# A change to a kernel

A Trainium2 kernel in raw Bass. Each change is traced through the code before it is run; then its result is given, and at the end why.

## The inputs

From the reference program:

~~~python
D_MODEL = 1024
BATCH = 1
SEQ = 256
DEPTH = 4
GRID_W = 64
CTX_LEN = 256
N_MIXERS = 3
N_HEADS = 16
HEAD_DIM = D_MODEL // N_HEADS
WIN_H = 8
WIN_W = 16
CONV_W = 3
POOL_WINDOWS = (2, 4, 8, 16)
N_POOL_GROUPS = len(POOL_WINDOWS)
POOL_GC = D_MODEL // N_POOL_GROUPS
D_FF = ((8 * D_MODEL // 3 + 255) // 256) * 256
N_MOD = 6
EPS = 1e-6
N_LAYERS_A = (DEPTH + 2) // 3
N_LAYERS_B = (DEPTH + 1) // 3
N_LAYERS_C = DEPTH // 3
kernel_name = "hybrid_natten_shortconv_pool_dit"
_drawn_inputs = setup_inputs
def setup_inputs(seed: int = 0) -> dict:
    key = jax.random.key(seed)
    ks = jax.random.split(key, 20)
    D, F = D_MODEL, D_FF
    f32 = jnp.float32
    def nrm(k, shape, s):
        return jax.random.normal(k, shape, f32) * s
    return {
        "x": nrm(ks[0], (BATCH, SEQ, D), 1.0),
        "c": nrm(ks[1], (BATCH, D), 1.0),
        "ctx": nrm(ks[2], (BATCH, CTX_LEN, D), 1.0),
        "c_ctx": nrm(ks[3], (D,), 1.0),
        "adaln_w": nrm(ks[4], (DEPTH, D, N_MOD * D), 0.5 * D ** -0.5),
        "adaln_b": nrm(ks[5], (DEPTH, N_MOD * D), 0.02),
        "norm_mix_g": 1.0 + nrm(ks[6], (DEPTH, D), 0.05),
        "norm_ffn_g": 1.0 + nrm(ks[7], (DEPTH, D), 0.05),
        "ffn_w1": nrm(ks[8], (DEPTH, D, F), D ** -0.5),
        "ffn_w3": nrm(ks[9], (DEPTH, D, F), D ** -0.5),
        "ffn_w2": nrm(ks[10], (DEPTH, F, D), F ** -0.5),
        "na_w_qkv": nrm(ks[11], (N_LAYERS_A, D, 3 * D), D ** -0.5),
        "na_w_o": nrm(ks[12], (N_LAYERS_A, D, D), D ** -0.5),
        "na_rpb": nrm(ks[13], (N_LAYERS_A, N_HEADS, 2 * WIN_H - 1, 2 * WIN_W - 1), 0.2),
        "sc_w_in": nrm(ks[14], (N_LAYERS_B, D, 3 * D), D ** -0.5),
        "sc_conv_w": nrm(ks[15], (N_LAYERS_B, CONV_W, D), CONV_W ** -0.5),
        "sc_w_out": nrm(ks[16], (N_LAYERS_B, D, D), D ** -0.5),
        "pool_w": nrm(ks[17], (N_LAYERS_C, N_POOL_GROUPS, POOL_GC, POOL_GC), POOL_GC ** -0.5),
        "pool_scale": 1.0 + nrm(ks[18], (N_LAYERS_C, D), 0.1),
        "final_g": 1.0 + nrm(ks[19], (D,), 0.05),
    }
def setup_inputs(seed=0):
    import zlib
    import numpy as np
    out = dict(_drawn_inputs(seed))
    spreads = {}
    factors = {'na_rpb': 8.0}
    for name, (base, spread) in spreads.items():
        noise = np.random.default_rng([zlib.crc32(name.encode()), seed]).standard_normal(out[name].shape)
        drawn = base * np.exp(spread * noise) if base else spread * noise
        out[name] = __import__('jax').numpy.asarray(drawn.astype(out[name].dtype))
    for name, factor in factors.items():
        out[name] = (out[name] * factor).astype(out[name].dtype)
    return out
~~~

## The kernel

This version passes the check below. Parts that the changes do not touch are left out, as marked.

~~~python
from contextlib import ExitStack
from typing import NamedTuple
import numpy as np
import concourse.bass as bass
from concourse import mybir
F32 = mybir.dt.float32
F32R = mybir.dt.float32r
ALU = mybir.AluOpType
ACT = mybir.ActivationFunctionType
AXX = mybir.AxisListType.X
P = 128
EPS = 1e-6
GRID_W = 64
WIN_W = 16
CONV_W = 3
POOL_WINDOWS = (2, 4, 8, 16)
# ... lines 17 to 19 left out
AC = 512
PAD = 8
class Phase(NamedTuple):
# ... lines 23 to 33 left out
    chunk0: int = 0
# ... lines 35 to 40 left out
def iterate(eng, first, count, body):
    if count == 1:
        body(first)
    else:
        with eng.Fori(first, first + count) as i:
            body(i)
def plan(kt, ff_tiles, depth, n_tok, n_lat):
    phases = []
    counts = {"unit": 0, "ada": 0, "chunk": 0}
    groups = N_MOD * kt * P // AC
    def add(name, layer, units, slabs, tokens, ada_iters=0, ada_layer=0, ada_group=0, chunks=0, **kw):
        phases.append(Phase(name, layer, units, slabs, tokens, counts["unit"], ada_iters=ada_iters,
                            ada_layer=ada_layer, ada_group=ada_group, ada_unit0=counts["ada"],
                            chunk0=counts["chunk"], **kw))
        counts["unit"] += units
        counts["ada"] += 2 * ada_iters
        counts["chunk"] += chunks
    wide = kt * P // UC
    half = (ff_tiles // 2 + 1) // 2 * 2
    for layer in range(depth):
        kind = layer % 3
        last = layer == depth - 1
        tok = n_lat if last else n_tok
        own = 2 if layer == 0 else 0
        if kind == 0:
            add("q", layer, wide, kt, tok, fresh=True, ada_iters=own, ada_group=4)
            add("k", layer, wide, kt, n_tok, ada_iters=own, ada_group=6)
            add("v", layer, wide, kt, n_tok, ada_iters=own, ada_group=8)
            add("wo", layer, wide, kt, tok, ada_iters=own, ada_group=10)
        elif kind == 1:
            add("conv", layer, 2 * wide, kt, tok, fresh=True)
            add("gateb", layer, wide, kt, tok, chunks=wide)
            add("scout", layer, wide, kt, tok)
        else:
            add("pool", layer, len(POOL_WINDOWS), kt // len(POOL_WINDOWS), tok, chunks=wide)
        nxt = 0 if last else 1
# ... lines 77 to 79 left out
        add("up", layer, tiles[0], kt, tok, per[0], layer + 1, 0, tiles[0] // 2, fresh=True)
        add("down", layer, 2 * wide, tiles[0] // 2, tok, per[1], layer + 1, per[0])
        add("up", layer, tiles[1], kt, tok, per[2], layer + 1, per[0] + per[1], tiles[1] // 2,
            tile0=tiles[0])
        add("down", layer, 2 * wide, tiles[1] // 2, tok, tile0=tiles[0])
    return phases
def build(nc, x, c, ctx, c_ctx, adaln_w, adaln_b, norm_mix_g, norm_ffn_g, ffn_w1, ffn_w3, ffn_w2,
          na_w_qkv, na_w_o, na_rpb, sc_w_in, sc_conv_w, sc_w_out, pool_w, pool_scale, final_g, out):
    _, SEQ, D = x.shape
    CTX = ctx.shape[1]
    DEPTH = adaln_w.shape[0]
    FF = ffn_w1.shape[2]
    HEADS, DR, DC = na_rpb.shape[1:]
    KT = D // P
    TOK = SEQ + CTX
    ROWS = SEQ // GRID_W
    HD = D // HEADS
# ... lines 97 to 100 left out
    assert (SEQ, CTX, HD, DEPTH, DR // 2 + 1) == (256, 256, 64, 4, 8) and ROWS <= 8 and FF % UC == 0
    phases = plan(KT, FT, DEPTH, TOK, SEQ)
    following = dict(zip(range(len(phases)), phases[1:]))
    HALF = phases[[p.name for p in phases].index("up")].units
    place = [(nc.sbuf_base + 63) // 64 * 64]
    def at(name, shape, dt, offset):
        return nc.alloc_sbuf_tensor_at(name, [P] + shape, dt, offset=offset)
    def new(name, shape, dt=F32):
        t = at(name, shape, dt, place[0])
        place[0] += (int(np.prod(shape)) * 4 + 63) // 64 * 64
        return t
    xT = new("xT", [KT, TOK])
    hhi = new("hhi", [KT, TOK], F32R)
    hlo_at = place[0]
    hlo = new("hlo", [KT, TOK], F32R)
    raw = new("raw", [2, 8, UC])
    whi = new("whi", [2, 8, UC], F32R)
    wlo = new("wlo", [2, 8, UC], F32R)
    araw_at = place[0]
    araw = new("araw", [2, 4, AC])
    acc = new("acc", [2, AC])
    u_at = place[0]
    uhi = new("uhi", [HALF, TOK], F32R)
    ulo = new("ulo", [HALF, TOK], F32R)
    qT = at("qT", [KT, TOK], F32, u_at)
    kT = at("kT", [KT, TOK], F32, u_at + KT * TOK * 4)
    vt = at("vt", [TOK // P, D], F32, u_at + 2 * KT * TOK * 4)
    yhi = at("yhi", [KT, TOK], F32R, u_at)
# ... lines 129 to 136 stand in the diff
    apro = [at(f"apro{g}", [KT, AC], F32, u_at + g * KT * AC * 4) for g in range(PG - 1)]
    apro += [at(f"apro{PG - 1}", [KT, AC], F32, araw_at)]
    xtok = at("xtok", [TOK // P, D], F32, hlo_at)
    work_at = place[0]
    TR = 3
    gs = new("gs", [2, TOK])
    tb = new("tb", [2, TOK])
    sq = new("sq", [2, TOK])
    acc2 = new("acc2", [2, TOK])
    rstd = new("rstd", [TOK])
    tr = new("tr", [TR, TOK])
    prob = at("prob", [4, TOK], F32, work_at)
    ptsb = at("ptsb", [2, TOK], F32, work_at + 4 * TOK * 4)
    otok = at("otok", [TOK // P, P], F32, work_at + 6 * TOK * 4)
    stage = at("stage", [3, P], F32, work_at)
    arow = at("arow", [2, AC], F32, work_at + 2 * TOK * 4)
    braw = new("braw", [2, 2, ROWS * GRID_W])
    biasm = new("biasm", [2, 2, ROWS * GRID_W])
    ones = new("ones", [P])
# ... lines 156 to 162 stand in the diff
    moda = new("moda", [2, KT])
    pgate = new("pgate", [2, KT])
    epst = new("epst", [1])
    nmx = new("nmx", [8])
    mx = new("mx", [2, 8])
    rsum = new("rsum", [8])
    rinv = new("rinv", [8])
    assert place[0] <= nc.sbuf_usable_end, place[0]
    pair = [nc.alloc_psum_tensor(f"pair{p}", [P, 2, 512], F32) for p in range(2)]
    sbank = [pair[0][:, 0, :], pair[0][:, 1, :], pair[1][:, 0, :], pair[1][:, 1, :]]
    ptb = [nc.alloc_psum_tensor(f"ptb{p}", [P, 512], F32) for p in range(2)]
    adap = nc.alloc_psum_tensor("adap", [P, 512], F32)
    ssp = nc.alloc_psum_tensor("ssp", [P, 512], F32)
    obank = [adap, ssp]
    psP = [pair[p][:, :, :] for p in range(2)]
    V_B = 0
# ... lines 179 to 196 left out
    for src, col in small:
        r = 0
        while r < src.shape[0]:
            n = min(src.shape[0] - r, P - (col + r) % P)
            small_parts.append((src[r:r + n, :], (col + r) // P, (col + r) % P, n))
            r += n
    def sem(name):
        return nc.alloc_semaphore(name)
    raw_in = [sem("raw_in0"), sem("raw_in1")]
    ada_in = [sem("ada_in0"), sem("ada_in1")]
    hi_done, lo_done, pe_done = sem("hi_done"), sem("lo_done"), sem("pe_done")
    drained = [sem("drained0"), sem("drained1")]
    ada_ops, ada_reduced = sem("ada_ops"), sem("ada_reduced")
    gs_ready, tb_ready, uhi_done, u_done = sem("gs_ready"), sem("tb_ready"), sem("uhi_done"), sem("u_done")
    conv_ops = sem("conv_ops")
    xt_done, sq_done, acc_done, ss_done, sd_done = (sem("xt_done"), sem("sq_done"), sem("acc_done"),
                                                     sem("ss_done"), sem("sd_done"))
    t_done, hh_done, h_done = sem("t_done"), sem("hh_done"), sem("h_done")
    chain_s = sem("dve_chain")
    s_done, mx_done, nm_done, p_done = sem("s_done"), sem("mx_done"), sem("nm_done"), sem("p_done")
    tr_done, pt_done, pv_done, ri_done, o_done = (sem("tr_done"), sem("pt_done"), sem("pv_done"),
                                                  sem("ri_done"), sem("o_done"))
    ot_done, ot_hi, ot_free = sem("ot_done"), sem("ot_hi"), sem("ot_free")
    bias_in = [sem("bias_in0"), sem("bias_in1")]
    bias_ready = sem("bias_ready")
    small_in, x_in = sem("small_in"), [sem("x_in0"), sem("x_in1")]
    apro_in = [sem(f"apro_in{g}") for g in range(PG)]
    arow_done, arow_out = sem("arow_done"), sem("arow_out")
# ... lines 225 to 231 stand in the diff
    ATT = [layer for layer in range(DEPTH) if layer % 3 == 0]
    JOBS = {layer: (2 * SEQ // P if layer == DEPTH - 1 else 2 * TOK // P) for layer in ATT}
    JBASE = {layer: sum(KT * JOBS[m] for m in ATT if m < layer) for layer in ATT}
    def job(layer, idx):
        per = JOBS[layer] // 2
        return idx // per, idx % per
    def width(qt):
        return TOK if qt < SEQ // P else CTX
    def finals(ph):
        return ph.name in ("wo", "scout", "pool") or (ph.name == "down" and ph.tile0 > 0)
    def norm_of(ph):
        return 2 * ph.layer + (2 if ph.name == "down" else 1)
    def pair_base(r):
        return (KT // 2) * (r - 1)
    def h_base(r):
# ... lines 247 to 249 left out
    def cols(s):
        return slice(s * SEQ, (s + 1) * SEQ)
# ... lines 252 to 254 left out
    def weight_src(ph, i, par):
        att = ph.layer // 3
        u = i * 2 + par
        rows = "(k p) n -> p k n"
        if ph.name in "qkv":
            return na_w_qkv[att].rearrange(rows, p=P)[:, :, bass.ds(u * UC + "qkv".index(ph.name) * D, UC)]
        if ph.name == "wo":
            return na_w_o[att].rearrange(rows, p=P)[:, :, bass.ds(u * UC, UC)]
        if ph.name == "conv":
            return sc_w_in[0].rearrange(rows, p=P)[:, :, bass.ds(i * UC + (1 + par) * D, UC)]
        if ph.name == "gateb":
            return sc_w_in[0].rearrange(rows, p=P)[:, :, bass.ds(u * UC, UC)]
        if ph.name == "scout":
            return sc_w_out[0].rearrange(rows, p=P)[:, :, bass.ds(u * UC, UC)]
        if ph.name == "pool":
            return pool_w[0, u].rearrange(rows, p=P)
        if ph.name == "up":
            w = (ffn_w1, ffn_w3)[par][ph.layer]
# ... lines 273 to 278 stand in the diff
            def load(ph, i, par):
                n = i * 2 + (ph.unit0 + par)
                if not (isinstance(i, int) and n < 2):
                    sp.wait_ge(lo_done, n - 1)
                sp.dma_start(raw[:, par, 0:ph.slabs, :], weight_src(ph, i, par)).then_inc(raw_in[par], 16)
            def load_ada(ph, i, par):
                a = i * 2 + (ph.ada_unit0 + par)
                if not (isinstance(i, int) and a < 2):
                    sp.wait_ge(ada_ops, a * 8 - 8)
                elif a < 2:
                    sp.wait_ge(apro_done, PG)
                sp.dma_start(araw[:, par, :, :], ada_src(ph.ada_layer, i + ph.ada_group, par))\
                    .then_inc(ada_in[par], 16)
            x_v = x[0].rearrange("(t p) d -> p t d", p=P)
            ctx_v = ctx[0].rearrange("(t p) d -> p t d", p=P)
            ts = SEQ // P
            sp.dma_start(xtok[:, 0:ts, :], x_v).then_inc(x_in[0], 16)
            sp.dma_start(xtok[:, ts:TOK // P, :], ctx_v).then_inc(x_in[1], 16)
            sp.wait_ge(small_in, 16 * len(small_parts))
            for g in range(PG):
                src = adaln_w[0].rearrange("(k p) n -> p k n", p=P)[:, :, g * AC:(g + 1) * AC]
                sp.dma_start(apro[g][:, :, :], src).then_inc(apro_in[g], 16)
            load(phases[0], 0, 0)
            load(phases[0], 0, 1)
            def biases(layer):
                a = ATT.index(layer)
                for h in range(HEADS):
                    if a or h >= 2:
                        sp.wait_ge(bias_ready, a * HEADS + h - 1)
                    for rq in range(ROWS):
                        r0 = rq % 2 * GRID_W
                        off = (a * HEADS + h) * DR * DC + (DR // 2 - rq) * DC + DC // 2 - (GRID_W - 1)
                        src = bass.AP(na_rpb.tensor, off, [[1, GRID_W], [DC, ROWS], [1, GRID_W]])
                        dst = braw[r0:r0 + GRID_W, h % 2, rq // 2, :].rearrange("p (r c) -> p r c", r=ROWS)
                        sp.dma_start(dst, src).then_inc(bias_in[h % 2], 16)
            for k, ph in enumerate(phases):
                nxt = following.get(k)
                for first, count, ada, last in sections(ph):
                    def body(i):
                        for par in range(2):
                            if not last:
# ... lines 320 to 327 left out
            for t in range(SEQ // P):
                sp.wait_ge(fin_ev, 2 * (t + 1))
                sp.dma_start(out[0, t * P:(t + 1) * P, :], fout[:, t, :]).then_inc(stored, 16)
            sp.wait_ge(stored, 16 * (SEQ // P))
        @block.gpsimd
        def _(pool):
            links = [0]
            def link(ins):
                links[0] += 1
                ins.then_inc(pool_c, 1)
                pool.wait_ge(pool_c, links[0])
            link(nc.gpsimd.memset(ident[:, :], 0.0))
# ... lines 340 to 344 left out
            link(nc.gpsimd.memset(flip[:, :], 0.0))
            for p0 in range(0, P, GRID_W):
                m = flip[p0:p0 + GRID_W, :]
                ins = nc.gpsimd.affine_select(out=m, in_=m, compare_op=ALU.not_equal, fill=1.0,
                                              base=-(p0 + GRID_W - 1), pattern=[[1, P]], channel_multiplier=1)
                ins.then_inc(consts, 1)
                pool.wait_ge(consts, 4 + p0 // GRID_W)
            link(nc.gpsimd.memset(mask[:, :], 0.0))
            hw = WIN_W // 2
            for p0 in range(0, P, GRID_W):
                m = mask[p0:p0 + GRID_W, 0:GRID_W - WIN_W]
                link(nc.gpsimd.affine_select(out=m, in_=m, compare_op=ALU.is_ge, fill=-BIG,
                                             base=hw - (GRID_W - 1), pattern=[[1, GRID_W - WIN_W]],
                                             channel_multiplier=1))
                m = mask[p0:p0 + GRID_W, WIN_W:GRID_W]
                link(nc.gpsimd.affine_select(out=m, in_=m, compare_op=ALU.is_ge, fill=-BIG,
                                             base=GRID_W - 1 + hw - 1 - WIN_W,
# ... lines 362 to 395 stand in the diff
                    for par in range(2):
                        pool.wait_ge(bias_in[par], (j + (a * KT + 1)) * 16 * ROWS)
                        if not start:
                            pool.wait_ge(nm_done, j * J + (B - J + par * (J // 2) + 2))
                        elif a:
                            pool.wait_ge(nm_done, B)
                        nc.gpsimd.tensor_tensor(
                            biasm[:, par, :, :].rearrange("p q (r c) -> p (q r) c", c=GRID_W),
                            braw[:, par, :, :].rearrange("p q (r c) -> p (q r) c", c=GRID_W),
                            wide_mask, ALU.add).then_inc(bias_ready, 1)
                masks(0, True)
# ... lines 407 to 413 stand in the diff
            def reduce_ada(ph, i):
                a = i * 2 + (ph.ada_unit0 + 1)
                pe.wait_ge(ada_ops, a * 8 + 8)
                for s in range(2):
                    for t in range(AG):
                        col = (i + ph.ada_group) * AG + (s * NC + t)
                        ins = mm(adap[:, bass.ds(col, 1)], acc[:, s, t * P:(t + 1) * P], ones[:, 0:1],
                                 start=True, stop=True)
                ins.then_inc(ada_reduced, 1)
            def source(ph, kt, par):
                n = slice(0, ph.tokens)
                if ph.name == "down":
                    t = par * ph.slabs + kt
                    return uhi[:, t, n], ulo[:, t, n]
                if ph.name == "scout":
                    return yhi[:, kt, n], ylo[:, kt, n]
                return hhi[:, kt, n], hlo[:, kt, n]
            def slab_wait(ph, i, par, kt):
# ... lines 432 to 434 left out
                elif ph.name == "scout" and par == 0 and kt % 2 == 0:
                    pe.wait_ge(u_done, ph.chunk0 - KT // 2 + kt // 2 + 1)
                elif ph.name == "down" and (par * ph.slabs + kt) % 2 == 0 or ph.name == "down" and kt == 0:
                    chunks = (HALF if ph.tile0 == 0 else FT - HALF) // 2
                    pe.wait_ge(u_done, ph.chunk0 - chunks + (par * ph.slabs + kt) // 2 + 1)
            def unit(ph, i, par, start, reduced=None):
                n = i * 2 + (ph.unit0 + par)
                if ph.name == "pool":
                    pe.wait_ge(u_done, ph.chunk0 + 2 * i + par + 1)
# ... lines 444 to 447 left out
                if ph.name == "v":
                    for tt in range(ph.tokens // P):
                        t = slice(tt * P, (tt + 1) * P)
                        o = out[:, tt // 2, tt % 2 * UC:(tt % 2 + 1) * UC]
                        for kt in range(ph.slabs):
                            mm(o, hhi[:, kt, t], whi[:, par, kt, :], start=kt == 0, stop=False)
                            mm(o, hlo[:, kt, t], whi[:, par, kt, :], start=False, stop=False)
                            ins = mm(o, hhi[:, kt, t], wlo[:, par, kt, :], start=False,
                                     stop=kt == ph.slabs - 1)
                        if reduced and tt == 0:
# ... lines 458 to 483 left out
            def attention(layer):
# ... lines 485 to 490 left out
                def scores(t):
# ... lines 492 to 496 left out
                    mm(sbank[t % 4][:, TOK - w:TOK], qT[f, j, qt * P:(qt + 1) * P], kT[f, j, TOK - w:TOK],
# ... lines 498 to 507 left out
                def values(t):
# ... lines 509 to 516 left out
                    c0 = (2 * j + p) * HD
                    for k in range(n):
                        ins = mm(obank[t % 2][:, 0:HD], ptsb[:, t % 2, k * P:(k + 1) * P],
                                 vt[:, TOK // P - n + k, c0:c0 + HD], start=k == 0, stop=k == n - 1)
# ... lines 521 to 548 left out
            def turn_x(kt):
                if kt >= 4:
                    pe.wait_ge(x_init, kt - 3)
                for tt in range(TOK // P):
                    ins = tp(sbank[kt % 4][:, tt * P:(tt + 1) * P], xtok[:, tt, kt * P:(kt + 1) * P],
# ... lines 554 to 608 left out
            for t in range(SEQ // P):
# ... lines 610 to 616 left out
        def _(act):
# ... lines 618 to 630 left out
            def drain(ph, i, par):
# ... lines 632 to 634 left out
                src = pair[par][:, :, 0:n]
                if ph.name in ("q", "k"):
                    act.wait_ge(pe_done, nn + 1)
                    if ph.name == "k":
                        go(kT[:, bass.ds(u * 2, 2), 0:n], src, ACT.Copy).then_inc(drained[par], 1)
# ... lines 640 to 644 left out
                        ins = go(qT[:, u * 2 + m, 0:n].rearrange("p (r c) -> p r c", c=GRID_W), turned,
                                 ACT.Copy, scale=SCALE)
                    ins.then_inc(drained[par], 1)
                elif ph.name == "v":
                    act.wait_ge(pe_done, nn + 1)
                    go(vt[:, :, bass.ds(u * UC, UC)],
                       pair[par][:, :, :].rearrange("p a (b c) -> p (a b) c", c=UC), ACT.Copy)\
                        .then_inc(drained[par], 1)
                elif ph.name == "up" and par == 0:
                    act.wait_ge(pe_done, nn + 1)
                    act.wait_ge(drained[1], i + ph.unit0 // 2)
                    go(gs[:, :, 0:n], src, ACT.Silu).then_inc(drained[par], 1)
                elif ph.name == "conv" and par == 0:
                    act.wait_ge(pe_done, nn + 1)
                    act.wait_ge(drained[1], i + ph.unit0 // 2)
                    go(gs[:, :, 0:n], src, ACT.Copy).then_inc(drained[par], 1)
# ... lines 661 to 666 stand in the diff
                if r:
                    act.wait_ge(t_done, KT * r)
                go(rstd[:, 0:n], ssp[:, 0:n], ACT.Sqrt, bias=epst[:, 0:1], scale=1.0 / D).then_inc(sd_done, 1)
            def norm(r):
                n = norm_tokens(r)
                layer, mix = r // 2, r % 2 == 0
                if r == 2 * DEPTH:
                    return
                for kt in range(KT):
                    act.wait_ge(t_done, KT * r + kt + 1)
# ... lines 677 to 683 stand in the diff
                    ins.then_inc(hh_done, 1)
            def attention(layer):
                J, B = JOBS[layer], JBASE[layer]
                a = ATT.index(layer)
                def exps(j, idx, start):
                    _, qt = job(layer, idx)
                    w = width(qt)
                    t = j * J + (B + idx)
                    act.wait_ge(nm_done, t + 1)
                    if not (start and idx < 4):
                        act.wait_ge(tr_done, t - 3)
                    if not start:
                        act.wait_ge(o_done, t - J + 1)
                    go(prob[:, idx % 4, 0:w], sbank[idx % 4][:, TOK - w:TOK], ACT.Exp,
                       bias=nmx[:, idx:idx + 1], accum_out=rsum[:, idx:idx + 1]).then_inc(p_done, 1)
                def copy_turned(j, idx, start):
# ... lines 700 to 706 left out
                def out_hi(j):
                    n = J // 4 * P
                    for half in range(2):
                        act.wait_ge(ot_done, j * 2 + (2 * KT * a + half + 1))
                        go(hhi[:, j, half * n:(half + 1) * n], obank[half][:, 0:n], ACT.Copy)\
# ... lines 712 to 726 left out
            for src, t, r0, n in small_parts:
                act.dma_start(stage[r0:r0 + n, t, :], src).then_inc(small_in, 16)
# ... lines 729 to 738 left out
            for kt in range(KT):
                act.wait_ge(x_init, kt + 1)
                square(0, kt // 2, kt % 2, TOK)
                if kt == KT // 2:
                    copy_rows(0)
            copy_rows(1)
            split_hi(phases[0], 0, 0)
            copy_rows(2)
            split_hi(phases[0], 0, 1)
            root(0)
            copy_rows(3)
            norm(0)
            for k, ph in enumerate(phases):
                nxt = following.get(k)
                for first, count, ada, last in sections(ph):
                    def body(i):
                        for par in range(2):
                            drain(ph, i, par)
                            if not last:
# ... lines 758 to 763 stand in the diff
                            if ph.name == "gateb":
                                chunk_hi(yhi[:, bass.ds((i * 2 + par) * 2, 2), 0:ph.tokens], ph.tokens,
                                         drained[par], i + (ph.unit0 // 2 + 1))
                            if finals(ph):
                                if ph.name != "down":
                                    q = i * 2 + par
                                elif par == 1:
                                    q = i
                                else:
                                    continue
                                r = norm_of(ph)
                                act.wait_ge(xt_done, q + pair_base(r) + 1)
                                square(r, q, 0, ph.tokens)
                                act.wait_ge(drained[par], i + (ph.unit0 // 2 + 1))
                                square(r, q, 1, ph.tokens)
                    iterate(act, first, count, body)
                if ph.name == "v":
                    attention(ph.layer)
                if finals(ph):
                    r = norm_of(ph)
# ... lines 784 to 791 stand in the diff
                    go(fout[:, t, b * 512:(b + 1) * 512], sbank[2 * t + b], ACT.Copy).then_inc(fin_ev, 1)
        @block.vector
        def _(dve):
            links = [0]
            def link(ins):
                links[0] += 1
                ins.then_inc(chain_s, 1)
                dve.wait_ge(chain_s, links[0])
            tt, ts, stt = nc.vector.tensor_tensor, nc.vector.tensor_scalar, nc.vector.scalar_tensor_tensor
            def split_lo(ph, i, par):
                n = i * 2 + (ph.unit0 + par)
                dve.wait_ge(hi_done, n + 1)
                tt(wlo[:, par, 0:ph.slabs, :], raw[:, par, 0:ph.slabs, :],
                   whi[:, par, 0:ph.slabs, :].bitcast(F32), ALU.subtract).then_inc(lo_done, 1)
            def ada(ph, i, par):
# ... lines 807 to 810 left out
                for k in range(4):
                    for s in range(2):
                        o = 2 * k + s
                        src = araw[:, par, k, :]
                        w = sc[:, 4 * par + k, s:s + 1]
                        if par == 0 and k == 0:
                            ins = ts(acc[:, s, :], src, w, None, ALU.mult)
                        else:
                            dve.wait_ge(ada_ops, a * 8 + (o - 1))
                            ins = stt(out=acc[:, s, :], in0=src, scalar=w, in1=acc[:, s, :],
                                      op0=ALU.mult, op1=ALU.add)
                        ins.then_inc(ada_ops, 1)
            def take_mod(layer, part0, part1, extra=None):
                c0, c1 = part0 * KT, part1 * KT
                for s in range(2):
                    ins = tt(modv[:, layer % 2, s, c0:c1], adap[:, s * NC + c0:s * NC + c1],
                             vecs[:, V_B + layer * NC + c0:V_B + layer * NC + c1], ALU.add)
                link(ins)
            def chunk_lo(chunk, hi, lo, n):
                dve.wait_ge(uhi_done, chunk + 1)
                tt(lo, tb[:, :, 0:n], hi.bitcast(F32), ALU.subtract).then_inc(u_done, 1)
            def residual(ph, i, par, q, last_sum):
                part = 5 if ph.name == "down" else 2
                for m in range(2):
                    for s in range(ph.tokens // SEQ):
# ... lines 836 to 840 left out
                        ins = stt(out=xa, in0=pair[par][:, m, cols(s)], scalar=gate, in1=xa,
                                  op0=ALU.mult, op1=ALU.add)
# ... lines 843 to 845 left out
            def add_squares(r, q, n):
                for m in range(2):
                    dve.wait_ge(sq_done, q * 2 + (KT * r + m + 1))
                    dve.wait_ge(acc_done, q * 2 + (7 * r + m + 1))
                    tt(acc2[:, m, 0:n], acc2[:, m, 0:n], sq[:, m, 0:n], ALU.add).then_inc(acc_done, 1)
# ... lines 851 to 854 left out
            def scales(r):
# ... lines 856 to 860 left out
                for s in range(norm_tokens(r) // SEQ):
                    ins = stt(out=moda[:, s, :], in0=modv[:, layer % 2, s, p0:p0 + KT], scalar=1.0,
                              in1=vecs[:, v0:v0 + KT], op0=ALU.add, op1=ALU.mult)
                link(ins)
            def reciprocal(r):
                n = norm_tokens(r)
                dve.wait_ge(sd_done, r + 1)
                link(nc.vector.reciprocal(rstd[:, 0:n], rstd[:, 0:n]))
            def norm(r):
                n = norm_tokens(r)
                layer, mix = r // 2, r % 2 == 0
                streams = n // SEQ
                def tr_free(kt):
                    if kt >= TR and pools(r):
                        dve.wait_ge(hh_done, KT * r + kt - TR + 1)
                    elif kt >= TR and r < 2 * DEPTH:
                        dve.wait_ge(h_done, h_base(r) + kt - TR + 1)
                def scaled(kt):
                    tr_free(kt)
                    for s in range(streams):
                        a = vecs[:, V_FG + kt:V_FG + kt + 1] if r == 2 * DEPTH else moda[:, s, kt:kt + 1]
                        dst = fin[:, kt, :] if r == 2 * DEPTH else tr[:, kt % TR, cols(s)]
                        ins = stt(out=dst, in0=xT[:, kt, cols(s)], scalar=a, in1=rstd[:, cols(s)],
                                  op0=ALU.mult, op1=ALU.mult)
                    ins.then_inc(t_done, 1)
                def low(kt):
                    dve.wait_ge(hh_done, KT * r + kt + 1)
                    if mix and layer % 3 == 2:
                        return
                    for s in range(streams):
                        c0 = (0 if mix else 3) * KT + kt
                        ins = stt(out=hlo[:, kt, cols(s)], in0=tr[:, kt % TR, cols(s)],
                                  scalar=modv[:, layer % 2, s, c0:c0 + 1],
                                  in1=hhi[:, kt, cols(s)].bitcast(F32), op0=ALU.add, op1=ALU.subtract)
                    ins.then_inc(h_done, 1)
                for kt in range(KT + 1):
                    if kt < KT:
                        scaled(kt)
# ... lines 899 to 914 stand in the diff
                def maxima(j, idx):
                    p, qt = job(layer, idx)
                    t = j * J + (B + idx)
                    s = sbank[idx % 4]
                    dve.wait_ge(s_done, t + 1)
                    if width(qt) == TOK:
                        dve.wait_ge(bias_ready, j * 2 + (a * HEADS + p + 1))
                    ins = nc.vector.reduce_max(mx[:, 1, idx:idx + 1], s[:, SEQ:TOK], AXX)
                    if width(qt) == TOK:
                        ins = nc.vector.tensor_tensor_reduce(s[:, 0:SEQ], s[:, 0:SEQ], biasm[:, p, qt, :], 1.0,
                                                             -BIG, ALU.add, ALU.max, mx[:, 0, idx:idx + 1])
                    ins.then_inc(mx_done, 1)
                    dve.wait_ge(mx_done, t + 1)
                    if width(qt) == TOK:
                        ins = ts(nmx[:, idx:idx + 1], mx[:, 0, idx:idx + 1], mx[:, 1, idx:idx + 1], -1.0,
                                 ALU.max, ALU.mult)
                    else:
                        ins = ts(nmx[:, idx:idx + 1], mx[:, 1, idx:idx + 1], -1.0, None, ALU.mult)
                    ins.then_inc(nm_done, 1)
                def normalise(j, idx, start):
# ... lines 935 to 941 left out
                    ts(otok[:, qt, p * HD:(p + 1) * HD], obank[idx % 2][:, 0:HD], rinv[:, idx:idx + 1], None,
                       ALU.mult).then_inc(o_done, 1)
                def out_lo(j):
                    n = J // 4 * P
                    for half in range(2):
                        dve.wait_ge(ot_hi, j * 2 + (2 * KT * a + half + 1))
                        c0 = half * n
                        tt(hlo[:, j, c0:c0 + n], obank[half][:, 0:n], hhi[:, j, c0:c0 + n].bitcast(F32),
                           ALU.subtract).then_inc(ot_free, 1)
# ... lines 951 to 966 left out
            def drain(ph, i, par):
                n = ph.tokens
                nn = i * 2 + (ph.unit0 + par)
                if ph.name == "up" and par == 1:
                    dve.wait_ge(drained[0], i + (ph.unit0 // 2 + 1))
                    if not (isinstance(i, int) and i + ph.chunk0 == 0):
                        dve.wait_ge(u_done, i + ph.chunk0)
                    dve.wait_ge(pe_done, nn + 1)
                    tt(tb[:, :, 0:n], gs[:, :, 0:n], pair[1][:, :, 0:n], ALU.mult).then_inc(drained[1], 1)
                elif ph.name == "gateb":
                    dve.wait_ge(conv_ops, 6 * KT // 2)
                    dve.wait_ge(u_done, i * 2 + (ph.chunk0 + par))
                    dve.wait_ge(pe_done, nn + 1)
                    tt(tb[:, :, 0:n], cv[:, bass.ds((i * 2 + par) * 2, 2), 0:n], pair[par][:, :, 0:n], ALU.mult)\
                        .then_inc(drained[par], 1)
                elif ph.name == "conv" and par == 1:
# ... lines 983 to 986 left out
                    tt(tb[:, :, 0:n], gs[:, :, 0:n], pair[1][:, :, 0:n], ALU.mult).then_inc(drained[1], 1)
                    dve.wait_ge(drained[1], i + (ph.unit0 // 2 + 1))
                    o = 0
                    for tap, (d0, s0) in ((1, (0, 0)), (0, (1, 0)), (2, (0, 1))):
                        w = SEQ - (tap != 1)
                        for m in range(2):
                            dst = cv[:, i * 2 + m, :].rearrange("p (s t) -> p s t", s=2)[:, :, d0:d0 + w]
                            src = tb[:, m, :].rearrange("p (s t) -> p s t", s=2)[:, :, s0:s0 + w]
                            wt = vecs[:, bass.ds(i * 2 + (V_CW + tap * KT + m), 1)]
                            if tap == 1:
                                ins = ts(dst, src, wt, None, ALU.mult)
                            else:
                                dve.wait_ge(conv_ops, i * 6 + (o - 1))
                                ins = stt(out=dst, in0=src, scalar=wt, in1=dst, op0=ALU.mult, op1=ALU.add)
# ... lines 1001 to 1010 left out
            for kt in range(KT):
                dve.wait_ge(xtr_done, kt + 1)
                nc.vector.tensor_copy(xT[:, kt, :], sbank[kt % 4]).then_inc(x_init, 1)
                if kt % 2 and kt < KT - 1:
                    add_squares(0, kt // 2, TOK)
# ... lines 1016 to 1023 left out
            for k, ph in enumerate(phases):
                nxt = following.get(k)
                if finals(ph):
                    start_squares(norm_of(ph))
                if ph.name == "down" and ph.tile0 and ph.layer < DEPTH - 1:
                    dve.wait_ge(ada_reduced, ph.ada_unit0 // 2)
                    take_mod(ph.layer + 1, 0, N_MOD)
                for first, count, with_ada, last in sections(ph):
                    def body(i):
                        for par in range(2):
                            if with_ada:
                                ada(ph, i, par)
                            drain(ph, i, par)
                            if ph.name == "gateb":
                                q = i * 2 + par
                                t = bass.ds(q * 2, 2)
                            if not last:
# ... lines 1041 to 1046 stand in the diff
                            if ph.name == "gateb":
                                chunk_lo(q + ph.chunk0, yhi[:, t, :], ylo[:, t, :], ph.tokens)
                            if finals(ph):
                                if ph.name != "down":
                                    if not (last and par == 1):
                                        add_squares(norm_of(ph), i * 2 + par, ph.tokens)
                                elif par == 1 and not last:
                                    add_squares(norm_of(ph), i, ph.tokens)
                    iterate(dve, first, count, body)
                if ph.name == "v":
                    if ph.ada_iters:
                        dve.wait_ge(ada_reduced, ph.ada_unit0 // 2 + ph.ada_iters)
                        take_mod(0, 2, 5)
                    attention(ph.layer)
                if ph.name == "wo" and ph.ada_iters:
                    dve.wait_ge(ada_reduced, ph.ada_unit0 // 2 + ph.ada_iters)
                    take_mod(0, 5, 6)
                if finals(ph):
                    r = norm_of(ph)
                    pooled = pools(r)
                    if pooled:
                        nl = r // 2
# ... lines 1069 to 1082 stand in the diff
def kernel(**inputs):
    import numpy as _np
    import concourse.bacc as _bacc
    from concourse import mybir as _mybir
    from concourse.bass_utils import run_bass_kernel_spmd as _run
    nc = _bacc.Bacc("TRN2", target_bir_lowering=False, num_devices=1)
    arrays, args = {}, []
    for name in _INS:
        a = _np.ascontiguousarray(inputs[name])
        arrays[f"in_{name}_dram"] = a
        args.append(nc.dram_tensor(f"in_{name}_dram", a.shape, _mybir.dt.from_np(a.dtype), kind="ExternalInput").ap())
    shape = inputs["x"].shape
    args.append(nc.dram_tensor("out_0_dram", shape, _mybir.dt.float32, kind="ExternalOutput").ap())
    build(nc, *args)
    r = _run(nc, [arrays], core_ids=[0])
    return r.results[0]["out_0_dram"]
~~~

## The check

Each version is built for the chip and then run in the instruction-level simulator with its race detector on. The run must end, and the outputs must be finite and agree with the reference within bounds. A version can fail by a data race, a semaphore race, a deadlock, NaN or inf, wrong values, a read of memory that it has not written, or a refusal by the build. The simulator fills memory that was never written with NaN and refuses most reads of bytes that still belong to an earlier tile.

## Change 1, to the kernel above

~~~diff
--- before.py
+++ after.py
@@ -129,8 +129,8 @@
     ylo = at("ylo", [KT, TOK], F32R, u_at + KT * TOK * 4)
     cv = at("cv", [KT, TOK], F32, u_at + 2 * KT * TOK * 4)
     PW = SEQ + 2 * PAD
-    hp = at("hp", [KT, 2, PW], F32, u_at)
-    pw = at("pw", [2, 2, 2, 2, PW], F32, u_at + KT * 2 * PW * 4)
+    hp = at("hp", [KT * 2, PW], F32, u_at)
+    pw = at("pw", [3, 2, 4, PW], F32, u_at + KT * 2 * PW * 4)
     fin = at("fin", [KT, SEQ], F32, u_at)
     fout = at("fout", [SEQ // P, D], F32, u_at + KT * SEQ * 4)
     PG = 2 * D // AC
@@ -156,7 +156,7 @@
     ident = new("ident", [P])
     flip = new("flip", [P])
     mask = new("mask", [GRID_W])
-    rcnt = new("rcnt", [len(POOL_WINDOWS), SEQ])
+    ratio = new("ratio", [len(POOL_WINDOWS), 2 * PAD])
     vecs = new("vecs", [3 * P])
     sc = new("sc", [KT, 2])
     modv = new("modv", [2, 2, NC])
@@ -225,7 +225,7 @@
     pool_c, consts = sem("pool_chain"), sem("consts")
     vt_done, vecs_done, silu_done, apro_done = sem("vt_done"), sem("vecs_done"), sem("silu_done"), sem("apro_done")
     xtr_done, x_init = sem("xtr_done"), sem("x_init")
-    pads_ready, means_ready = sem("pads_ready"), sem("means_ready")
+    pads_ready, sums_ready = sem("pads_ready"), sem("sums_ready")
     fin_tr, fin_ev, stored = sem("fin_tr"), sem("fin_ev"), sem("stored")
     def norm_tokens(r):
         return SEQ if r >= 2 * DEPTH - 1 else TOK
@@ -273,6 +273,19 @@
             return w.rearrange(rows, p=P)[:, :, bass.ds(i * UC + ph.tile0 * P, UC)]
         k0 = ph.tile0 + par * ph.slabs
         return ffn_w2[ph.layer].rearrange(rows, p=P)[:, k0:k0 + ph.slabs, bass.ds(i * UC, UC)]
+    def window_sums(g, eng, link):
+        src, lo, hi, step, k = hp[:, 4 * g:4 * g + 4, :], 0, PW, 1, 0
+        ins = None
+        while 2 * step <= POOL_WINDOWS[g]:
+            if ins:
+                link(ins)
+            dst = pw[:, 2 if g == len(POOL_WINDOWS) - 1 else g % 2, k % 2, :, :]
+            back, fwd = (1, 0) if step == 1 else (step // 2, step // 2)
+            lo, hi = lo + back, hi - fwd
+            ins = eng.tensor_tensor(dst[:, :, lo:hi], src[:, :, lo - back:hi - back],
+                                    src[:, :, lo + fwd:hi + fwd], ALU.add)
+            src, step, k = dst, 2 * step, k + 1
+        return ins
     with nc.Block() as block:
         @block.sync
         def _(sp):
@@ -362,34 +375,16 @@
                                              pattern=[[-1, GRID_W - WIN_W]], channel_multiplier=-1))
             for g, win in enumerate(POOL_WINDOWS):
                 hw = win // 2
-                link(nc.gpsimd.memset(rcnt[:, g, hw:SEQ - hw + 1], 1.0 / win))
                 for e in range(hw):
-                    link(nc.gpsimd.memset(rcnt[:, g, e:e + 1], 1.0 / (e + hw)))
+                    nc.gpsimd.memset(ratio[:, g, e:e + 1], win / (e + hw))
                 for e in range(1, hw):
-                    link(nc.gpsimd.memset(rcnt[:, g, SEQ - e:SEQ - e + 1], 1.0 / (e + hw)))
+                    nc.gpsimd.memset(ratio[:, g, 2 * PAD - e:2 * PAD - e + 1], win / (e + hw))
             wide_mask = mask[:, :].unsqueeze(1).to_broadcast([P, 2 * ROWS, GRID_W])
-            def pooling():
+            def widest_sums():
                 r = [q for q in range(2 * DEPTH) if pools(q)][0]
-                for g, win in enumerate(POOL_WINDOWS):
-                    pool.wait_ge(hh_done, KT * r + 2 * g + 2)
-                    if g == 0:
-                        pool.wait_ge(pads_ready, 1)
-                    src, lo, hi, step = hp[:, 2 * g:2 * g + 2, :, :], 0, PW, 1
-                    k = 0
-                    while 2 * step <= win:
-                        if g >= 2 and k == 0:
-                            pool.wait_ge(tb_ready, g - 1)
-                        dst = pw[:, g % 2, k % 2, :, :, :]
-                        back, fwd = (1, 0) if step == 1 else (step // 2, step // 2)
-                        lo, hi = lo + back, hi - fwd
-                        link(nc.gpsimd.tensor_tensor(dst[:, :, :, lo:hi], src[:, :, :, lo - back:hi - back],
-                                                     src[:, :, :, lo + fwd:hi + fwd], ALU.add))
-                        src, step, k = dst, 2 * step, k + 1
-                    counts = rcnt[:, g, :].unsqueeze(1).to_broadcast([P, 2, SEQ])
-                    for m in range(2):
-                        ins = nc.gpsimd.tensor_tensor(pw[:, g % 2, k % 2, m, :, PAD:PAD + SEQ],
-                                                      src[:, m, :, PAD:PAD + SEQ], counts, ALU.mult)
-                    ins.then_inc(means_ready, 1)
+                pool.wait_ge(hh_done, KT * (r + 1))
+                pool.wait_ge(pads_ready, 1)
+                window_sums(len(POOL_WINDOWS) - 1, nc.gpsimd, link).then_inc(sums_ready, 1)
             for a, layer in enumerate(ATT):
                 J, B = JOBS[layer], JBASE[layer]
                 def masks(j, start):
@@ -407,7 +402,7 @@
                 with pool.Fori(1, KT) as j:
                     masks(j, False)
                 if a == 0:
-                    pooling()
+                    widest_sums()
         @block.tensor
         def _(pe):
             mm, tp = nc.tensor.matmul, nc.tensor.transpose
@@ -661,6 +656,8 @@
             def chunk_hi(dst, n, ready, count):
                 act.wait_ge(ready, count)
                 go(dst, tb[:, :, 0:n], ACT.Copy).then_inc(uhi_done, 1)
+            def pool_hi(g):
+                chunk_hi(hhi[:, 2 * g:2 * g + 2, :], TOK, tb_ready, g + 1)
             def root(r):
                 n = norm_tokens(r)
                 act.wait_ge(ss_done, r + 1)
@@ -677,7 +674,7 @@
                     for s in range(n // SEQ):
                         bias = modv[:, layer % 2, s, (0 if mix else 3) * KT + kt:(0 if mix else 3) * KT + kt + 1]
                         if mix and layer % 3 == 2:
-                            dst = hp[:, kt, s, PAD:PAD + SEQ]
+                            dst = hp[:, 2 * kt + s, PAD:PAD + SEQ]
                         else:
                             dst = hhi[:, kt, cols(s)]
                         ins = go(dst, tr[:, kt % TR, cols(s)], ACT.Identity, bias=bias)
@@ -758,6 +755,8 @@
                                 split_hi(ph, i + 1, par)
                             elif nxt:
                                 split_hi(nxt, 0, par)
+                            if ph.name == "pool" and not last:
+                                pool_hi(i * 2 + par + 2)
                             if ph.name == "up" and par == 1:
                                 chunk_hi(uhi[:, bass.ds(i * 2, 2), 0:ph.tokens], ph.tokens,
                                          drained[1], i + (ph.unit0 // 2 + 1))
@@ -784,8 +783,8 @@
                     root(r)
                     norm(r)
                     if pools(r):
-                        for g in range(len(POOL_WINDOWS)):
-                            chunk_hi(hhi[:, 2 * g:2 * g + 2, :], TOK, tb_ready, g + 1)
+                        for g in range(2):
+                            pool_hi(g)
             for t in range(SEQ // P):
                 act.wait_ge(fin_tr, t + 1)
                 for b in range(2):
@@ -899,16 +898,24 @@
                     if kt and r < 2 * DEPTH:
                         low(kt - 1)
             def pooled_tiles(ph, g):
-                if g < len(POOL_WINDOWS):
-                    k = g + 1
-                    dve.wait_ge(means_ready, g + 1)
-                if g:
-                    chunk_lo(ph.chunk0 + g - 1, hhi[:, 2 * g - 2:2 * g, :], hlo[:, 2 * g - 2:2 * g, :], TOK)
-                if g < len(POOL_WINDOWS):
-                    dve.wait_ge(u_done, ph.chunk0 + g)
-                    tt(tb[:, :, :].rearrange("p m (s t) -> p m s t", s=2),
-                       pw[:, g % 2, k % 2, :, :, PAD:PAD + SEQ],
-                       hp[:, 2 * g:2 * g + 2, :, PAD:PAD + SEQ], ALU.subtract).then_inc(tb_ready, 1)
+                win = POOL_WINDOWS[g]
+                hw = win // 2
+                if g == len(POOL_WINDOWS) - 1:
+                    dve.wait_ge(sums_ready, 1)
+                else:
+                    link(window_sums(g, nc.vector, link))
+                sums = pw[:, 2 if g == len(POOL_WINDOWS) - 1 else g % 2, g % 2, :, PAD:PAD + SEQ]
+                for c0, n in ((0, hw), (SEQ - hw + 1, hw - 1)):
+                    if n:
+                        e0 = 0 if c0 == 0 else 2 * PAD - n
+                        ins = tt(sums[:, :, c0:c0 + n], sums[:, :, c0:c0 + n],
+                                 ratio[:, g, e0:e0 + n].unsqueeze(1).to_broadcast([P, 4, n]), ALU.mult)
+                link(ins)
+                dve.wait_ge(u_done, ph.chunk0 + g)
+                stt(out=tb[:, :, :].rearrange("p m (s t) -> p (m s) t", s=2), in0=sums, scalar=1.0 / win,
+                    in1=hp[:, 4 * g:4 * g + 4, PAD:PAD + SEQ], op0=ALU.mult, op1=ALU.subtract)\
+                    .then_inc(tb_ready, 1)
+                chunk_lo(ph.chunk0 + g, hhi[:, 2 * g:2 * g + 2, :], hlo[:, 2 * g:2 * g + 2, :], TOK)
             def attention(layer):
                 J, B = JOBS[layer], JBASE[layer]
                 a = ATT.index(layer)
@@ -1041,6 +1048,8 @@
                                 split_lo(ph, i + 1, par)
                             elif nxt:
                                 split_lo(nxt, 0, par)
+                            if ph.name == "pool" and not last:
+                                pooled_tiles(ph, i * 2 + par + 2)
                             if ph.name == "up" and par == 1:
                                 t = bass.ds(i * 2, 2)
                                 chunk_lo(i + ph.chunk0, uhi[:, t, 0:ph.tokens], ulo[:, t, 0:ph.tokens], ph.tokens)
@@ -1069,14 +1078,14 @@
                         for s in range(2):
                             ins = tt(pgate[:, s, :], modv[:, nl % 2, s, 2 * KT:3 * KT],
                                      vecs[:, V_PS:V_PS + KT], ALU.mult)
-                        nc.vector.memset(hp[:, :, :, 0:PAD], 0.0)
-                        nc.vector.memset(hp[:, :, :, PAD + SEQ:PW], 0.0).then_inc(pads_ready, 1)
+                        nc.vector.memset(hp[:, :, 0:PAD], 0.0)
+                        nc.vector.memset(hp[:, :, PAD + SEQ:PW], 0.0).then_inc(pads_ready, 1)
                     scales(r)
                     reciprocal(r)
                     norm(r)
                     if pooled:
-                        for g in range(len(POOL_WINDOWS) + 1):
-                            pooled_tiles(following[k], g)
+                        pooled_tiles(following[k], 0)
+                        pooled_tiles(following[k], 1)
 _INS = ["x", "c", "ctx", "c_ctx", "adaln_w", "adaln_b", "norm_mix_g", "norm_ffn_g", "ffn_w1", "ffn_w3",
         "ffn_w2", "na_w_qkv", "na_w_o", "na_rpb", "sc_w_in", "sc_conv_w", "sc_w_out", "pool_w",
         "pool_scale", "final_g"]
~~~

### Trace

**Step 1. Hunks in order.**
- `hp` becomes [16, 272] and `pw` becomes [3, 2, 4, 272], both over the `u_at` area.
- `rcnt` [4, 256] becomes `ratio` [4, 16].
- `means_ready` becomes `sums_ready`.
- `window_sums(g, eng, link)` is new: adds from `hp` into `pw`, on either engine.
- Pool: `ratio` memsets lose their `link`; `pooling` becomes `widest_sums` (g = 3 only).
- ACT: `pool_hi(g)` is new; `hp` is indexed by `2 * kt + s`; tiles 0 and 1 follow the norm, and tiles 2 and 3 move into the pool phase body.
- DVE: `pooled_tiles` makes sums for g = 0..2, corrects edges, writes `tb`, and does its own `chunk_lo`; tiles 2 and 3 move into the body. Pad memsets take the new shape.

**Step 2. Space and aliasing.** `hp` takes 16·272·4 = 17408 bytes and `pw` takes 24·272·4 = 26112, together 43520. FF is 2816, so FT is 22, and `half` is 12. The line giving `tiles` is left out, but `cv` already ends at `u_at` + 3·16384 = 49152, beyond `pw`'s end. `ratio` is smaller than `rcnt`, so later addresses only move down.

**Step 3. Window arithmetic.** First pass: lo, hi = 1, 272, reading [0:271] and [1:272], which gives x[t-1]+x[t]. Second: back = fwd = 1, range 2..271, reading 1..270 and 3..272, all written. Third: 4..269. Fourth: 8..265. The needed range is 8..264, so every read falls on written bytes.

The last k is 0, 1, 2, 3 for g = 0..3, so the last half is 0, 1, 0, 1, which equals the `g % 2` in `sums`. The first index is 0, 1, 0, 2 in both functions. The slot names agree.

**Step 4. Edge ratios.** For g = 3, hw = 8: the left memsets fill columns 0..7 with 16/(e+8), and the right ones fill 15 down to 9. The reader takes columns 0..7 for tokens 0..7, and e0 = 9, n = 7 for tokens 249..255. Token 256-e meets column 16-e, whose count is e+8, which is right. For g = 0, left is column 0 (2/1), and n = 0 on the right is skipped by `if n`. Column 8 is unwritten but never read. Scaling by 1/win then gives sum/count, less `hp`: the old formula.

**Step 5. Row order.** `hp` row 2·kt+s means rows 4g..4g+3 are (2g,s0),(2g,s1),(2g+1,s0),(2g+1,s1). `tb` as `p (m s) t` has strides 512 and 256, so (m s) merges at step 256 in the same order. All operands of the `stt` are [P,4,256] in SBUF, and the float scalar has the form used in `scales`. The ratio operand is broadcast with step 0 in a middle dim, the form `wide_mask` has. GpSimd touches only SBUF.

**Step 6. Are the unlinked `ratio` memsets ordered before DVE reads?** Tiles 0..2 do not wait for `sums_ready`. After the memsets, Pool runs `masks(0, True)`, whose adds carry `.then_inc(bias_ready, 1)`, and DVE in layer 0 does `dve.wait_ge(bias_ready, ...)` in `maxima`. The Trainium skill's GPSIMD page says an instruction completes when all eight cores are done, and its TensorE page calls GPSIMD's queue strict FIFO per Q7. So a finished bias add on every core implies that core's earlier memsets ran. Memset and add split partitions alike, and the targets are disjoint. The removed `link` calls raised only `pool_c`, and `links` counts in step with them. Closed by `bias_ready`.

**Step 7. hp to its readers.** On DVE, `low(kt)` waits `hh_done` ≥ 8r+kt+1 before its early return, up to kt = 7, so all of ACT's writes are seen before `pooled_tiles(.., 0)`. The pads are DVE's own memsets; after them `scales` and `reciprocal` each issue a linked instruction on the same in-order engine and wait for it. On Pool, `hh_done` ≥ 8(r+1) and `pads_ready` ≥ 1 cover g = 3. The older content of the area was read by layer 1's second `down`; DVE drained every unit of it before the norm, and ACT's `hh_done` follows from that, so Pool's write to `pw[2]` is ordered too.

**Step 8. DVE read-after-write.** g = 2: each add is linked before the next, the returned one by the outer `link`. The two edge multiplies touch disjoint columns and the second is linked; in-order completion covers the first. Then `stt` reads. Every dependent read-after-write pair among the adds, the multiplies and the `stt` has a `chain_s` wait between. For g = 3, `sums_ready` precedes the multiplies. g = 2's write to `pw[0,0]` follows g = 0's `stt`, because `chunk_lo` of g = 0 had to see `uhi_done`, which ACT raised after `tb_ready`.

**Step 9. tb reuse.** Tile g waits `u_done` ≥ chunk0+g, meaning chunk g-1's low part is complete, itself after ACT's high part. ACT waits `tb_ready` ≥ g+1, and DVE's `chunk_lo` waits `uhi_done` ≥ chunk0+g+1. Both ends count one per tile over four tiles, and the phase declares `chunks=wide` = 4.

**Step 10. Can the interleaving block?** The pool phase has 4 units, two iterations. `sections` is left out; a non-last part of the two iterations has a count of one, so `iterate` passes a Python integer and `POOL_WINDOWS[g]` is indexable.
- i = 0, par 0: PE unit 0 needs `u_done` chunk0+1, already met. DVE drains, does `split_lo`, then tile 2, then waits in `chunk_lo` for ACT.
- ACT did `split_hi`, then `pool_hi(2)`, waiting `tb_ready` 3; that needs DVE past `split_lo`, whose `hi_done` ACT already raised. ACT then squares; DVE's `add_squares` waits for that.
- par 1: the same with tile 3; Pool's sums need only the finished norm.
- i = 1: units 2 and 3 wait for chunk0+3 and chunk0+4, both supplied before DVE drains them.

No cycle appears. The insides of `residual` are partly left out, but it precedes the tile on DVE and its `xt_done` is raised before.

**Step 11. hhi and hlo hazards.** Tile 2 writes tiles 4:6 while PE can be reading for unit 1, and tile 3 writes 6:8 after PE has finished units 0 and 1. `pool` has slabs = 2 per unit, so units 0 and 1 use 0:4; the unit's exact index line is left out. The next writers of `uhi` over `hp` and `pw` come in `up`, after `drained[1]`, which DVE raises after its last tile. Pool's reads end before `sums_ready`.

**Step 12. Weighing.** No fault was found. The riskiest new access is DVE's read of `ratio`, closed by `bias_ready` and Pool's in-order queue; next is the tile work inside the pool body, closed by the `tb_ready`, `uhi_done`, `u_done` chain. The remaining doubt lies in unprinted lines. The forecast is a pass.

Verdict before the run: it passes the check (chance of passing: 88 in 100).

### Result

The version passed the check.

## Why change 1 passed

A near version failed with a data race:

~~~text
RaceCondition: Single-core race (core 0)
WRITE(pw_66) without proper synchronization with prior op READ(pw_66) which is Pool instruction #61, but this WRITE is only synchronized with Pool instructions through #59.
Prior Instruction I-1303 :  PL TensorTensor wait:S[pool_chain]>=8 out=[dt.float32@pw_66_set+3266:[[4352, 128], [272, 4], [1, 269]]] in=[dt.float32@pw_66_set+2177:[[4352, 128], [272, 4], [1, 269]], dt.float32@pw_66_set+2179:[[4352, 128], [272, 4], [1, 269]]] op=AluOpType.add  update:S[pool_chain]++1
[cut]
~~~

From that version to this one:

~~~diff
--- before.py
+++ after.py
@@ -131,5 +131,5 @@
     PW = SEQ + 2 * PAD
     hp = at("hp", [KT * 2, PW], F32, u_at)
-    pw = at("pw", [2, 2, 4, PW], F32, u_at + KT * 2 * PW * 4)
+    pw = at("pw", [3, 2, 4, PW], F32, u_at + KT * 2 * PW * 4)
     fin = at("fin", [KT, SEQ], F32, u_at)
     fout = at("fout", [SEQ // P, D], F32, u_at + KT * SEQ * 4)
@@ -280,5 +280,5 @@
             if ins:
                 link(ins)
-            dst = pw[:, g % 2, k % 2, :, :]
+            dst = pw[:, 2 if g == len(POOL_WINDOWS) - 1 else g % 2, k % 2, :, :]
             back, fwd = (1, 0) if step == 1 else (step // 2, step // 2)
             lo, hi = lo + back, hi - fwd
@@ -905,5 +905,5 @@
                 else:
                     link(window_sums(g, nc.vector, link))
-                sums = pw[:, g % 2, g % 2, :, PAD:PAD + SEQ]
+                sums = pw[:, 2 if g == len(POOL_WINDOWS) - 1 else g % 2, g % 2, :, PAD:PAD + SEQ]
                 for c0, n in ((0, hw), (SEQ - hw + 1, hw - 1)):
                     if n:
~~~

The easiest place to break is `pw`. The change splits the window sums over two engines: Pool makes g = 3 in `widest_sums`, while DVE makes g = 0, 1, 2. Both may start once the norm's `hh_done` increments have landed, and DVE waits for `sums_ready` only at g = 3. Nothing orders DVE's g = 1 sums against Pool's.

In the near version both used `pw[:, g % 2, k % 2, :, :]`, so g = 1 and g = 3 shared slot 1. The message fits. A half of `pw` is 4·272 = 1088 elements, so slot 1 starts at 2176. Pool #61 reads from 2177 and 2179 (`pw[1, 0]`) and writes from 3266 (`pw[1, 1]`, column 2), 269 wide: the second add of g = 3. The unordered write is likely DVE's first g = 1 add into `pw[1, 0]`; the message does not name it.

`2 if g == len(POOL_WINDOWS) - 1 else g % 2`, with a third slot in `pw` and the same index in `sums`, gives Pool its own memory until `sums_ready`. In the kernel before the change two slots sufficed: Pool made every sum in one `link` chain, DVE only read them, and `tb_ready` guarded reuse. The deciding rule, from code and message: overlapping accesses on different engines, at least one of them a write, need a semaphore between them.

The trace in hindsight. Steps 3, 7 and 8 carried the relevant facts: the slots run 0, 1, 0, 2, Pool writes `pw[2]`, and reuse of slot 0 stays on DVE. None asked whether Pool's g = 3 sums run beside DVE's g = 1 sums, nor said that slot 2 is what keeps them apart. Step 12 ranked `ratio` as the riskiest access; the near run shows `pw` was the tighter one. Steps 10 and 11 rested on left-out lines (`sections`, parts of `residual`, the unit's index line); step 2 noted the left-out `tiles` line but argued from the end of `cv` instead. For the simulator, the pass settles those doubts and the unlinked `ratio` memsets; it settles nothing about the chip.

To carry over. When part of a chain on one engine moves to a second engine, list which scratch slot each engine writes at each step, and check that any shared slot has a semaphore wait between the two, or that the slots are disjoint.
